# A change to a kernel

A Trainium2 kernel in raw Bass. Each change is traced through the code before it is run; then its result is given, and at the end why.

## The inputs

From the reference program:

~~~python
D_MODEL = 1024
BATCH = 1
SEQ = 256
DEPTH = 1
GRID_W = 64
CTX_LEN = 256
D_MIX = D_MODEL
D_FOURIER = D_MIX // 4
FOURIER_GROUPS = 4
D_FG = D_FOURIER // FOURIER_GROUPS
HEAD_DIM = 64
NA_HEADS = (D_MIX // 2) // HEAD_DIM
D_NA = NA_HEADS * HEAD_DIM
D_CONV = D_MIX - D_FOURIER - D_NA
CONV_WIDTH = 3
D_IN_PROJ = D_FOURIER + 3 * D_NA + 3 * D_CONV
NA_KH = 8
NA_KW = 16
NA_QB = 16
NA_KB = 32
N_GROUPS = 4
EXPERTS_PER_GROUP = 8
N_EXPERTS = N_GROUPS * EXPERTS_PER_GROUP
TOP_K = 2
D_EXPERT = 512
EPS = 1e-6
NEG_INF = -1e30
DEPTH_2 = 4
N_HEADS = D_MODEL // HEAD_DIM
SWA_KV_HEADS = max(1, N_HEADS // 8)
N_MIXERS = 3
SB_BLOCK = 128
MOBA_BLOCK = 256
MOBA_TOPK = 3
MOBA_QCHUNK = 16
SWA_WINDOW = 128
ROPE_THETA = 10000.0
D_FF = -(-8 * D_MODEL // (3 * 256)) * 256
_drawn_inputs = setup_inputs
def setup_inputs(seed=0):
    out = dict(first_inputs(seed))
    for name, value in second_inputs(seed + 1).items():
        if name != "x":
            out[name + "_2"] = value
    return out
def setup_inputs(seed=0):
    import zlib
    import numpy as np
    out = dict(_drawn_inputs(seed))
    spreads = {}
    factors = {'norm2': 2.68,
     'rpb': 8.0,
     'b_rg': 8.0,
     'b_re': 5.396,
     'norm_gain_2': 4.065,
     'moba_qk_gain_2': 8.0,
     'swa_qk_gain_2': 8.0,
     'swa_sinks_2': 200.0}
    for name, (base, spread) in spreads.items():
        noise = np.random.default_rng([zlib.crc32(name.encode()), seed]).standard_normal(out[name].shape)
        drawn = base * np.exp(spread * noise) if base else spread * noise
        out[name] = __import__('jax').numpy.asarray(drawn.astype(out[name].dtype))
    for name, factor in factors.items():
        out[name] = (out[name] * factor).astype(out[name].dtype)
    return out
~~~

## The kernel

This version passes the check below. Parts that the changes do not touch are left out, as marked.

~~~python
from contextlib import ExitStack
import numpy as np
import concourse.bass as bass
from concourse import mybir
F32 = mybir.dt.float32
F32R = mybir.dt.float32r
ALU = mybir.AluOpType
ACT = mybir.ActivationFunctionType
AX = mybir.AxisListType
P = 128
D = 1024
KT = D // P
T = 256
# ... lines 14 to 21 left out
PAIRS = D // (2 * HD)
# ... lines 23 to 30 left out
RING = 3
SLOT = 4096
# ... lines 33 to 36 left out
KINDS = ("sb", "moba", "swa", "sb")
SPLIT = ("sb", "moba")
CONST = {}
# ... lines 40 to 63 left out
FIRST = {}
_at = 0
for _name, _n, _ in PHASES:
    FIRST[_name] = _at
    _at += _n
def build(nc, ins, out):
    layers = range(LAYERS)
    ctx = ExitStack()
    with ctx:
# ... lines 73 to 91 left out
        work = sb("work", [P, 3, 4 * 2 * T])
# ... lines 93 to 115 left out
        bank = [ctx.enter_context(nc.psum_tensor(f"bank{i}", [P, 512], F32)) for i in range(8)]
# ... lines 117 to 161 left out
        part = split_views([as_parts(f"ring{s}", [P, SLOT]) for s in range(RING)],
# ... lines 163 to 174 left out
        mix_hi, mix_lo = tiles_at("work", KT, 2 * KT * T), tiles_at("mixT", KT)
        w_out_hi = [nc.alloc_sbuf_tensor_at("w_out_hi0", [P, KT, P], F32R, offset=offset["const_sb"] + 4 * CONST["dft"][0]),
                    nc.alloc_sbuf_tensor_at("w_out_hi1", [P, KT, P], F32R, offset=offset["gact0"])]
        w_out_hi = [t[:, :, :] for t in w_out_hi] + part["whi"][0:2]
        first_gu_hi = [nc.alloc_sbuf_tensor_at(f"first_gu_hi{f}", [P, KT, P], F32R, offset=offset[n])[:, :, :] for f, n in enumerate(("qk", "qr"))]
        second_gu_hi = [nc.alloc_sbuf_tensor_at(f"second_gu_hi{f}", [P, KT, P], F32R, offset=offset["work"] + 4 * (2 * KT * T + f * KT * P))[:, :, :]
                        for f in range(2)]
        gained_hi, gained_lo = tiles_at("work", KT), tiles_at("work", KT, KT * T)
# ... lines 183 to 202 left out
        used = [sem(f"used{s}") for s in range(RING)]
# ... lines 204 to 210 left out
        ada_used, ada_taken, mods_taken = sem("ada_used"), sem("ada_taken"), sem("mods_taken")
# ... lines 212 to 216 left out
        y_done, x_done = sem("y_done"), sem("x_done")
# ... lines 218 to 222 left out
        sk = {n: sem("sb_" + n) for n in (
            "qk_ready", "v_ready", "scores", "zm_ready", "spread", "ln", "sp_ready", "sp_high", "sp_low", "suffix",
            "w_ready", "a_ready", "o_done", "o_ready")}
        sf = {n: sem("sf_" + n) for n in (
            "qk_proj", "squared", "ssum", "ln", "rinv", "qn_ready", "rope", "rot", "qr_ready", "v_ready", "scores",
            "s_ready", "mx", "m_ready", "sink_in", "e_ready", "rs", "p_ready", "t_done", "pt_act", "pt_dve",
            "o_done", "o_ready")}
# ... lines 230 to 238 left out
        attn_hi, attn_lo, o_low, piece_used = (sem(n) for n in ("attn_hi", "attn_lo", "o_low", "piece_used"))
# ... lines 240 to 250 left out
        def wait_used(eng, n, r=0):
            eng.wait_ge(used[n % RING], n // RING + 1 + r)
# ... lines 253 to 274 left out
        def moe_branches(eng, expert, packed, before=None, last=None, rest=None):
# ... lines 276 to 310 left out
        GROUP = 3
# ... lines 312 to 319 left out
        def paired(i):
            return PAIRED + i
# ... lines 322 to 354 left out
        def out_splits(layer):
            return piece_splits(layer) + PIECES * (KINDS[layer] in SPLIT)
# ... lines 357 to 455 left out
        def _(pool):
# ... lines 457 to 470 left out
            pool.wait_ge(na["s_ready"], 2 * NA_PAIRS)
# ... lines 472 to 476 left out
            def turn(g):
                n = 4 * len(chunks_of(g))
                pool.wait_ge(ada_taken, g + 1)
# ... lines 480 to 503 left out
        def _(pe):
# ... lines 505 to 538 left out
            def split_product(dst, w, x, start, stop, shared=False):
                for a, b in ((0, 0), (0, 1), (1, 0)):
                    m = mm(dst, w[a], x[b], start=start and (a, b) == (0, 0), stop=stop and a == 1, skip_group_check=shared)
                return m
            def wide_product(dst, w, x, start, stop):
                high_product(dst, w[0], x, start)
                return low_product(dst, w[1], x, stop)
            def high_product(dst, w, x, start):
                mm(dst[:, :], w, both(*x), start=start, stop=False)
            def low_product(dst, w, x, stop):
                return mm(dst[:, 0:T], w, x[0], start=False, stop=stop)
            def chunk3(n, cols):
                return slot(n)[:, 0:KT * cols].rearrange("p (k n) -> p k n", k=KT)
            def spread_row():
                pe.wait_ge(pool_made, 3)
                pe.wait_ge(x_done, KT * 2 + 4)
# ... lines 555 to 585 stand in the diff
                c = d // 4
                n = FIRST["out_0"] + c
                b, at = MIX_TILES[d]
                cols = slice(d % 4 * P, (d % 4 + 1) * P)
                for step in range(k0, k1):
                    k = MIX_ORDER[step]
                    if d % 4 == 0 and step % 2 == 0:
                        pe.wait_ge(attn_lo, 3 * NA_PAIRS + 4 * c + step // 2 + 1)
# ... lines 594 to 598 left out
                    m = split_product(bank[b][:, at:at + T], (w_hi_k, part["w_gu"](n, d % 4)[:, k, :]), (mixed_hi[k], mix_lo[:, k, :]),
# ... lines 600 to 617 left out
            def ada(n, dst, r=0):
                wait_chunk(pe, n, r)
                four_tiles(dst, c_wide, chunk3(n, 512)).then_inc(used[n % RING], 1)
# ... lines 621 to 630 left out
            def group_rows(g, place, lo=0, hi=GROUP):
                for c, m in enumerate(chunks_of(g)):
                    if not lo <= c < hi:
                        continue
                    if m in SUMMED:
                        sum_rows(m, group_bank(place, c))
                        continue
                    wait_ada(pe, m)
                    four_tiles(group_bank(place, c), c2_wide, ada_buffer(m).rearrange("p (k n) -> p k n", k=KT)).then_inc(
                        spare_used if m == SPARE else ada_used, 1)
# ... lines 641 to 659 left out
            project(bank[1][:, T:2 * T], chunk3(n, 512), 384, hT).then_inc(used[n % RING], 1)
# ... lines 661 to 669 left out
            project(bank[3][:, T:2 * T], chunk3(n, 512), 384, hT).then_inc(used[n % RING], 1)
# ... lines 671 to 678 left out
            def pair_project(dst, x, j, tokens, ready=None):
                pe.wait_ge(attn_lo, 3 * j + x + 1)
# ... lines 681 to 701 left out
            def na_pair(j, first, last):
# ... lines 703 to 720 left out
                if not last:
                    pair_project(bank[1][:, T:2 * T], 2, j, ctx_parts).then_inc(used[n0 % RING], 1)
# ... lines 723 to 731 left out
                if not last:
# ... lines 733 to 740 left out
                    else:
                        pe.wait_ge(na["s_ready"], 2 * j)
# ... lines 743 to 754 left out
            for d in range(KT):
                m = mix_out(d, KT - 1, KT)
                if d in (1, 5, 6):
                    m.then_inc(y_done, 1)
                elif d % 4 == 3:
                    m.then_inc(used[(FIRST["out_0"] + d // 4) % RING], 1)
# ... lines 761 to 846 left out
            def expert(e, h, p):
                pe.wait_ge(comb_sel, e + 1)
                mm(bank[3][:, 0:T], cst("ones")[0:E, :], comb_e[:, 0:T], start=True, stop=True).then_inc(comb_bc, 1)
                w_gu = [expert_chunk(c, h, p).rearrange("p (k n) -> p k n", k=4) for c in range(2)]
# ... lines 851 to 878 left out
            def rest():
                norm_twice()
                for i in layers:
                    if i == 0:
                        pe.wait_ge(ada_taken, 1)
# ... lines 884 to 888 left out
                    def sb_values(c):
                        for kk in range(4):
# ... lines 891 to 893 left out
                            pe.wait_ge(attn_lo, piece_splits(i) + p + 1)
# ... lines 895 to 902 left out
                            m.then_inc(piece_used if kk < 3 else used[piece_chunk(i, p) % RING], 1)
                    def sb_queries(j):
                        for f in range(2):
# ... lines 906 to 908 left out
                            pe.wait_ge(attn_lo, piece_splits(i) + p + 1)
# ... lines 910 to 912 left out
                            m.then_inc(piece_used if p % 4 < 3 else used[piece_chunk(i, p) % RING], 1)
                    def sb_output(j):
                        pe.wait_ge(sk["a_ready"], base + j + 1)
                        if j == 0:
                            pe.wait_ge(sk["v_ready"], 4 * (split_before(i) + 1))
                        else:
                            pe.wait_ge(o_low, PAIRS * i + j)
                        for kt in range(TT):
                            (a, b), (c, d) = tri(kt)
                            for h in range(2):
                                m = mm(bank[3][64 * h:64 * h + 64, a:b], vv_all[:, kt, P * j + 64 * h:P * j + 64 * h + 64], probT_l[:, h, c:d],
                                       start=kt == 0, stop=kt == TT - 1, skip_group_check=True)
                        m.then_inc(sk["o_done"], 1)
                    def sb_suffix(j):
                        pe.wait_ge(sk["sp_low"], base + j + 1)
# ... lines 928 to 932 left out
                        m.then_inc(sk["suffix"], 1)
                    def sb_scores(j):
                        if j == 0:
                            pe.wait_ge(sk["v_ready"], 4 * (split_before(i) + 1))
                        else:
                            pe.wait_ge(sk["zm_ready"], base + j)
                        pe.wait_ge(sk["qk_ready"], base + j + 1)
# ... lines 940 to 943 left out
                        m.then_inc(sk["scores"], 1)
                    def sb():
                        for c in range(2):
                            sb_values(c)
                        for j in range(PAIRS):
                            if i == 0 and j == PAIRS - 2:
                                group_rows(2, "step")
                            sb_queries(j)
                            if j >= 2:
                                sb_output(j - 2)
                            sb_scores(j)
                            if i == 0 and j == 1:
                                pe.wait_ge(ada_taken, 2)
                            if j >= 1:
                                sb_suffix(j - 1)
                            if j == 0:
                                if i == 0:
                                    group_rows(1, "attn", 1)
# ... lines 962 to 968 stand in the diff
                        lo = part["w_piece"](piece_chunk(i, p), p % 4).rearrange("p (k n) -> p k n", k=KT)
                        pe.wait_ge(attn_lo, piece_splits(i) + p + 1)
                        if f == 0 and g > 0:
                            pe.wait_ge(sf["qn_ready"], 4 * (g - 1) + 2 * x + 2)
                        elif f == 0 and x == 1:
                            pe.wait_ge(sk["v_ready"], 4 * split_before(i) + 2)
                        for k in range(KT):
                            m = split_product(bank[x][:, f * T:(f + 1) * T], (hi[:, k, :], lo[:, k, :]),
                                              (part["xsq"][:, k, :], part["hT"][:, k, :]), k == 0, k == KT - 1)
                        m.then_inc(piece_used if p % 4 < 3 else used[piece_chunk(i, p) % RING], 1)
# ... lines 979 to 983 left out
                    def moba_scores(g):
                        pe.wait_ge(sf["qr_ready"], 2 * g + 2)
                        if g == 0:
                            pe.wait_ge(sk["v_ready"], 4 * (split_before(i) + 1))
# ... lines 988 to 995 left out
                    def moba_turn(j):
                        pe.wait_ge(sf["p_ready"], j + 1)
                        for h in range(2):
                            c = j % 2 * 2 + h
                            for at in range(0, TRI, P):
                                m = nc.tensor.transpose(bank[4 + c][:, at:at + P], prob_l[:, c, at:at + P], cst("ident"))
                        m.then_inc(sf["t_done"], 1)
                    def moba_output(j):
                        pe.wait_ge(sf["pt_act"], j + 1)
                        if j > 0:
                            pe.wait_ge(o_low, PAIRS * i + j)
                        for kt in range(TT):
                            (a, b), (c, d) = tri(kt)
                            for h in range(2):
                                m = mm(bank[3][64 * h:64 * h + 64, a:b], vv_all[:, kt, P * j + 64 * h:P * j + 64 * h + 64], probT_l[:, h, c:d],
                                       start=kt == 0, stop=kt == TT - 1, skip_group_check=True)
                        m.then_inc(sf["o_done"], 1)
                    def moba():
# ... lines 1014 to 1017 left out
                        for g in range(FOURS):
# ... lines 1019 to 1021 left out
                            if g > 0:
                                moba_turn(2 * g - 2)
# ... lines 1024 to 1028 left out
                            if g > 0:
                                moba_output(2 * g - 2)
                                moba_turn(2 * g - 1)
                            if g < FOURS - 1:
                                moba_project(g + 1, 0, 1)
# ... lines 1034 to 1044 stand in the diff
                        w = chunk3(n, 3 * P)
                        project(bank[0][:, 0:T], w, 0, hT, x0)
                        project(bank[0][:, T:2 * T], w, P, hT).then_inc(sw["k_proj"], 1)
                        rows(bank[1][:, 0:T].rearrange("p (t n) -> p t n", t=TT), w, 2 * P, P, hT).then_inc(used[n % RING], 1)
                        pe.wait_ge(sw["squared"], 1)
                        mm(bank[2][:, :], cst("headones"), xsq[:, 0:2, :], start=True, stop=True).then_inc(sf["ssum"], 1)
                    def swa_query(j, k0, k1):
                        n = FIRST["qs"] + j // 4
                        if j % 4 == 0 and k0 == 0:
                            wait_chunk(pe, n)
                        w = chunk3(n, 512)
                        for k in range(k0, k1):
                            m = mm(bank[j % 2][:, 0:T], w[:, k, j % 4 * P:(j % 4 + 1) * P], hT[:, k, :], start=k == 0, stop=k == KT - 1)
                        if k1 == KT:
                            m.then_inc(used[n % RING] if j % 4 == 3 else sf["qk_proj"], 1)
# ... lines 1060 to 1078 left out
                    def swa_values(j):
                        pe.wait_ge(sf["pt_act"], base + j + 1)
                        pe.wait_ge(sf["pt_dve"], j + 1)
                        if j > 0:
                            pe.wait_ge(o_low, PAIRS * i + j)
                        for kt in range(TT):
                            (a, b), (c, d) = tri(kt)
                            for h in range(2):
                                m = mm(bank[3][64 * h:64 * h + 64, a:b], vv[:, kt, 64 * group(j):64 * group(j) + 64], probT_l[:, h, c:d],
                                       start=kt == 0, stop=kt == TT - 1, skip_group_check=True)
                        m.then_inc(sf["o_done"], 1)
                    def swa():
# ... lines 1091 to 1095 left out
                        swa_square_sum(0)
                        pe.wait_ge(sf["v_ready"], 1)
                        pe.wait_ge(sw["k_ready"], 1)
# ... lines 1099 to 1106 stand in the diff
                                swa_query(j, KT // 2, KT)
# ... lines 1108 to 1128 stand in the diff
                        for f in range(4):
                            pe.wait_ge(gu_sum, 4 * (GU * i + step - 1) + f + 1)
                            pe.wait_ge(w_hi, 4 * split_count(i, step) + f + 1)
                            for k in range(KT):
                                high_product(bank[f], gu_hi(step, f)[:, k, :], (part["xsq"][:, k, :], part["hT"][:, k, :]), k == 0)
                            pe.wait_ge(w_lo, 4 * split_count(i, step) + f + 1)
                            for k in range(KT):
                                m = low_product(bank[f], part["w_gu"](n, f)[:, k, :], (part["xsq"][:, k, :], part["hT"][:, k, :]), k == KT - 1)
                            m.then_inc(tile_done if f < 3 else used[n % RING], 1)
                    def first_w(f, k):
                        return gu_hi(0, f)[:, k, :], part["w_gu"](n0, f)[:, k, :]
# ... lines 1140 to 1143 left out
                    def gained_gate():
                        pe.wait_ge(x_done, KT * (2 + 2 * i) + 5)
                        pe.wait_ge(w_lo, 4 * split_count(i, 0) + 1)
                        for k in range(KT):
# ... lines 1148 to 1152 left out
                            m = split_product(bank[5][:, 0:T], first_w(0, k), (gained_hi[:, k, :], gained_lo[:, k, :]), k == 0, k == KT - 1, True)
                        m.then_inc(tile_done, 1)
                    def first_gate_up():
                        pe.wait_ge(w_lo, 4 * split_count(i, 0) + 4)
                        for k in range(KT):
                            pe.wait_ge(h_lo, split_norms(i, True) + KT + k + 1)
                            for f in range(1, 4):
                                m = wide_product(bank[f], first_w(f, k), (part["xsq"][:, k, :], part["hT"][:, k, :]), k == 0, k == KT - 1)
                                if k == KT - 1:
                                    m.then_inc(tile_done if f < 3 else used[n0 % RING], 1)
# ... lines 1163 to 1167 left out
                    def down(step, r):
# ... lines 1169 to 1172 left out
                        for f in range(4):
                            def operands(k):
                                at = (k - parts[f]) * P
                                return (part["whd"][f][:, at:at + P], part["w_down"](n, f)[:, at:at + P],
# ... lines 1177 to 1191 left out
                            m.then_inc(tile_done if f < 3 else used[n % RING], 1)
# ... lines 1193 to 1196 left out
        def _(act):
# ... lines 1198 to 1204 left out
            def norm(e, src, ready, out_t, g, shift, between=None, high=None, early=None, middle=None, mods=2):
# ... lines 1206 to 1218 left out
                for k in range(KT):
# ... lines 1220 to 1222 left out
                    if high is not None:
                        A(part["xsq"][:, k, :], xn[:, k, :], ACT.Identity, bias=shift(k)).then_inc(h_hi, 1)
# ... lines 1225 to 1231 left out
            def group_out(g, place):
# ... lines 1233 to 1236 left out
                m.then_inc(ada_taken, 1)
# ... lines 1238 to 1264 left out
            def cast_pair(j, x):
# ... lines 1266 to 1269 left out
                copy(w_pair_hi[x].rearrange("p k n -> p (k n)"), w_pair[x]).then_inc(attn_hi, 1)
            def cast_out(c, p):
                if c == 1:
                    wait_chunk(act, FIRST["out_0"] + 1)
                elif p == 2:
                    wait_chunk(act, FIRST["out_0"])
                elif p == 1:
                    act.wait_ge(na["k_landed"], 16 * (NA_PAIRS + 1))
                else:
                    act.wait_ge(na["q_landed"], 16 * (NA_PAIRS + 2))
                copy(out_hi[c][p], full["w_piece"](FIRST["out_0"] + c, p)).then_inc(attn_hi, 1)
# ... lines 1281 to 1299 left out
            def na_pair(j, first, last):
                if not first:
# ... lines 1302 to 1304 left out
                    m.then_inc(na["s_ready"], 1)
# ... lines 1306 to 1397 left out
            def spare_row():
                act.wait_ge(spare_used, 1)
                copy(row_out(3), four_of(group_bank("turn", 3))).then_inc(ada_taken, 1)
# ... lines 1401 to 1403 left out
            def cast_piece(i, p):
# ... lines 1405 to 1408 left out
                copy(piece_hi[p % 3], full["w_piece"](piece_chunk(i, p), p % 4)).then_inc(attn_hi, 1)
# ... lines 1410 to 1423 left out
            for k in range(KT):
                act.wait_ge(xn_ready, KT * 3 + k + 1)
                A(part["xsq"][:, k, :], xn[:, k, :], ACT.Identity, bias=mod[:, k:k + 1]).then_inc(h_hi, 1)
            for i in layers:
                if i > 0:
# ... lines 1429 to 1431 left out
                    split_h = KINDS[i] in SPLIT
# ... lines 1433 to 1435 left out
                def cast_out(c, f):
                    n = FIRST[f"out_{i + 1}"] + c
                    if f == 0:
                        wait_chunk(act, n)
                    copy(w_out_hi[f], full["w_gu"](n, f)).then_inc(attn_hi, 1)
                def sb():
# ... lines 1442 to 1447 left out
                    def exponent(j):
                        act.wait_ge(sk["w_ready"], base + j + 1)
                        A(probT_l[:, :, 0:TRI], prob_l[:, 2:4, 0:TRI], ACT.Exp).then_inc(sk["a_ready"], 1)
                    def mixed(j):
                        act.wait_ge(sk["o_done"], base + j + 1)
                        copy(mix_hi[:, j, :], bank[3][:, 0:T]).then_inc(sk["o_ready"], 1)
# ... lines 1454 to 1459 stand in the diff
                            act.wait_ge(sk["zm_ready"], base + j)
                            if j >= 2:
                                act.wait_ge(sk["suffix"], base + j - 1)
                            A(lne, zm[(j - 1) % 2], ACT.Abs).then_inc(sk["spread"], 1)
                            act.wait_ge(sk["spread"], 2 * (base + j) - 1)
                            A(lne, lne, ACT.Exp, scale=-1.0).then_inc(sk["spread"], 1)
                            act.wait_ge(sk["spread"], 2 * (base + j))
                            A(lne, lne, ACT.Ln, bias=1.0).then_inc(sk["ln"], 1)
                        if j >= 2:
                            exponent(j - 2)
                        if j >= 1:
                            act.wait_ge(sk["sp_ready"], base + j)
                            copy(sp_hi, soft_l[:, 2:4, :]).then_inc(sk["sp_high"], 1)
# ... lines 1473 to 1475 left out
                            cast_piece(i, V_PIECES + 2 * (j + 1) + 1)
                        if j < PAIRS:
                            wait_piece_used(act, i, V_PIECES + 2 * j + 1)
# ... lines 1479 to 1485 stand in the diff
                    mixed(PAIRS - 1)
                    cast_out(0, 2)
                    cast_out(0, 3)
# ... lines 1489 to 1505 left out
                def moba_taken(j):
                    act.wait_ge(sf["t_done"], j + 1)
                    for h in range(2):
                        m = copy(probT_l[:, h, 0:TRI], bank[4 + j % 2 * 2 + h][:, 0:TRI])
                    m.then_inc(sf["pt_act"], 1)
                def moba_high(j):
                    act.wait_ge(sf["o_done"], j + 1)
                    copy(mix_hi[:, j, :], bank[3][:, 0:T]).then_inc(sf["o_ready"], 1)
                def moba():
# ... lines 1515 to 1518 left out
                    for g in range(FOURS):
# ... lines 1520 to 1526 left out
                        if g > 0:
                            moba_taken(2 * g - 2)
# ... lines 1529 to 1531 left out
                        if g > 0:
                            moba_high(2 * g - 2)
                            moba_taken(2 * g - 1)
                        if g < FOURS - 1:
                            cast_piece(i, at + 6)
                            cast_piece(i, at + 7)
                            moba_square(g + 1, 0)
                        if g > 0:
# ... lines 1540 to 1550 stand in the diff
                    cast_out(0, 2)
                    cast_out(0, 3)
                def swa_inverse(n, cols, dst_ln, dst):
                    act.wait_ge(sf["ssum"], base + n)
                    A(dst_ln, cols, ACT.Ln, scale=1.0 / HD, bias=cst("eps")).then_inc(sf["ln"], 1)
# ... lines 1556 to 1572 left out
                def swa():
                    act.wait_ge(sw["k_proj"], 1)
                    copy(k_raw, bank[0][:, :])
                    A(xsq[:, 0:2, :], pair_of(bank[0]), ACT.Square).then_inc(sw["squared"], 1)
                    swa_inverse(1, pair_of(bank[2]), xn[:, 0:2, :], xn[:, 2:4, :])
# ... lines 1578 to 1590 stand in the diff
                            act.wait_ge(sf["t_done"], base + j - 1)
                            copy(probT_l[:, 0, 0:TRI], bank[6][:, 0:TRI]).then_inc(sf["pt_act"], 1)
                        if j < PAIRS:
# ... lines 1594 to 1596 left out
                    cast_out(0, 2)
                    cast_out(0, 3)
                if KINDS[i] == "swa":
                    swa()
                elif KINDS[i] == "sb":
                    sb()
                else:
                    moba()
                group_out(paired(i), "pairs")
                n0 = FIRST[f"gu_{i}"]
                n1 = FIRST[f"down_{i}"]
                def split(step, r, f, down=False):
# ... lines 1609 to 1614 left out
                    elif not down and step == 0:
                        act.wait_ge(y_done, 3 + 6 * i + (f + 2 if f > 1 else 1))
# ... lines 1617 to 1624 left out
                    copy(part["whd"][f] if down else gu_hi(step, f), (full["w_down"] if down else full["w_gu"])(n, f)).then_inc(w_hi, 1)
# ... lines 1626 to 1659 left out
                for f in range(4):
                    if f < 3:
                        act.wait_ge(y_done, 3 + 6 * i + f + 1)
                    else:
                        wait_used(act, FIRST[f"out_{i + 1}"])
# ... lines 1665 to 1685 left out
                for k in range(KT):
                    act.wait_ge(xn_ready, tiles_before(5 + 2 * i) + k + 1)
                    A(part["xsq"][:, k, :], xn[:, k, :], ACT.Identity, bias=shift2[:, k:k + 1]).then_inc(h_hi, 1)
# ... lines 1689 to 1695 left out
                def hidden(p):
                    act.wait_ge(ffn_hid, GU * i + p + 1)
                    copy(part["hid_hi"][p], hid[:, 2 * p:2 * p + 2, :]).then_inc(f_hi, 1)
# ... lines 1699 to 1721 left out
        def _(dve):
# ... lines 1723 to 1751 left out
            def update(c, f, n, a, g):
                mod = mods(a - 1)
                if f < 3:
                    dve.wait_ge(y_done, MIX_DONE + 6 * (a - 1) + 3 * c + f + 1)
# ... lines 1756 to 1798 left out
            def low_pair(j, x):
                dve.wait_ge(attn_hi, 3 * j + x + 1)
                V.tensor_tensor(w_pair_lo[x], w_pair[x], w_pair_hi[x].rearrange("p k n -> p (k n)").bitcast(F32), ALU.subtract).then_inc(attn_lo, 1)
# ... lines 1802 to 1819 left out
            def low_out(c, step):
                p = OUT_PIECES[step]
                dve.wait_ge(attn_hi, 3 * NA_PAIRS + 4 * c + step + 1)
                V.tensor_tensor(part["w_piece"](FIRST["out_0"] + c, p), full["w_piece"](FIRST["out_0"] + c, p), out_hi[c][p].bitcast(F32),
                                ALU.subtract).then_inc(attn_lo, 1)
            def low_mixed(j):
                if j == 2:
                    for k, hi, done in ((0, first_hi, 2), (6, conv_hi, 3)):
                        dve.wait_ge(h_hi, 2 * KT + done)
                        V.tensor_tensor(mix_lo[:, k:k + 2, :], mixT[:, k:k + 2, :], hi.bitcast(F32), ALU.subtract).then_inc(h_lo, 1)
                dve.wait_ge(h_hi, 2 * KT + j + (2 if j > 1 else 0))
                V.tensor_tensor(mix_lo[:, 1 + j, :], bank[3][:, 0:T], mixed_hi[1 + j].bitcast(F32), ALU.subtract).then_inc(h_lo, 1)
# ... lines 1832 to 1834 left out
            def ada_dots(j, q0, q1):
                for q in range(q0, q1):
# ... lines 1837 to 1841 left out
                    if q % 4 == 3:
                        m.then_inc(used[n % RING], 1)
            def na_pair(j, first, last):
                if not first:
# ... lines 1846 to 1849 left out
                    m.then_inc(na["s_ready"], 1)
                    dve.wait_ge(na["s_ready"], 2 * j)
# ... lines 1852 to 1895 left out
            for d, (b, at) in enumerate(((0, 0), (0, T), (2, 0), (2, T), (1, 0), (1, T), (6, 0), (7, 0))):
                if d == 2 or d == 7:
                    wait_used(dve, FIRST["out_0"] + d // 4)
                elif d in (0, 4, 6):
                    dve.wait_ge(y_done, d // 2 if d else 1)
# ... lines 1901 to 2043 left out
            def low_piece(i, p):
                dve.wait_ge(attn_hi, piece_splits(i) + p + 1)
                n = piece_chunk(i, p)
                V.tensor_tensor(part["w_piece"](n, p % 4), full["w_piece"](n, p % 4), piece_hi[p % 3].bitcast(F32), ALU.subtract).then_inc(attn_lo, 1)
# ... lines 2048 to 2059 left out
            for i in layers:
# ... lines 2061 to 2065 left out
                def low_out(c, f):
                    n = FIRST[f"out_{i + 1}"] + c
                    dve.wait_ge(attn_hi, out_splits(i) + 4 * c + f + 1)
                    V.tensor_tensor(part["w_gu"](n, f), full["w_gu"](n, f), w_out_hi[f][:, :, :].bitcast(F32),
                                    ALU.subtract).then_inc(attn_lo, 1)
                def low_mix(k, j, at):
                    dve.wait_ge(k["o_ready"], j)
                    V.tensor_tensor(mix_lo[:, at, :], bank[3][:, 0:T], mix_hi[:, at, :].bitcast(F32), ALU.subtract).then_inc(o_low, 1)
                def sb_taken(c):
                    wait_piece_used(dve, i, 4 * c + 3)
                    for t in range(TT):
                        V.tensor_copy(vv_all[:, t, 512 * c:512 * (c + 1)], bank[(1, 4)[c] + t][:, :]).then_inc(sk["v_ready"], 1)
                def sb():
# ... lines 2079 to 2084 left out
                    def weigh(j):
                        dve.wait_ge(sk["suffix"], base + j + 1)
                        for h in range(2):
                            m = V.tensor_tensor(prob_l[:, 2 + h, 0:TRI], zm[j % 2][:, h, :], bank[6 + h][:, 0:TRI], ALU.subtract)
                        m.then_inc(sk["w_ready"], 1)
                    for j in range(PAIRS + 1):
                        if j >= 1:
                            dve.wait_ge(sk["scores"], base + j)
                            for h in range(2):
                                m = V.scalar_tensor_tensor(zm[(j - 1) % 2][:, h, :], bank[4 + h][:, 0:TRI], SCALE, cst("mask_sb"), ALU.mult, ALU.add)
                            m.then_inc(sk["zm_ready"], 1)
# ... lines 2096 to 2103 left out
                        if j >= 1:
                            dve.wait_ge(sk["ln"], base + j)
                            V.scalar_tensor_tensor(soft_l[:, 2:4, 0:TRI], zm[(j - 1) % 2], 0.0, prob_l[:, 0:2, 0:TRI],
                                                   ALU.max, ALU.add).then_inc(sk["sp_ready"], 1)
# ... lines 2108 to 2111 left out
                        if j >= 1:
                            dve.wait_ge(sk["sp_high"], base + j)
                            V.tensor_tensor(sp_lo, soft_l[:, 2:4, :], sp_hi.bitcast(F32), ALU.subtract).then_inc(sk["sp_low"], 1)
# ... lines 2115 to 2144 left out
                def moba_maxima(j):
# ... lines 2146 to 2149 left out
                    m.then_inc(sf["s_ready"], 1)
                    dve.wait_ge(sf["s_ready"], j + 1)
# ... lines 2152 to 2155 left out
                def moba_scale(j):
                    r = j % 2
                    dve.wait_ge(sf["e_ready"], j + 1)
                    V.reciprocal(stat[:, 4 * r + 3, :], stat[:, 4 * r + 2, :]).then_inc(sf["rs"], 1)
                    dve.wait_ge(sf["rs"], j + 1)
                    for q, (a, b) in enumerate(((0, P), (P, TRI))):
                        m = V.tensor_tensor(prob_l[:, 2 * r:2 * r + 2, a:b], prob_l[:, 2 * r:2 * r + 2, a:b],
                                            stat[:, 4 * r + 3, q:4:2].unsqueeze(2).broadcast_to([P, 2, b - a]), ALU.mult)
                    m.then_inc(sf["p_ready"], 1)
                def moba():
# ... lines 2166 to 2172 left out
                    for g in range(FOURS):
                        at = V_PIECES + 4 * g
                        if g > 0:
                            moba_maxima(2 * g - 2)
                            moba_maxima(2 * g - 1)
                            moba_scale(2 * g - 2)
                        moba_rope(g, 0)
                        if g > 0:
                            moba_scale(2 * g - 1)
# ... lines 2182 to 2190 left out
                            low_mix(sf, 2 * g, 2 * g - 1)
                        if g < FOURS - 2:
                            low_piece(i, at + 8)
# ... lines 2194 to 2201 stand in the diff
                    low_out(0, 2)
                    low_out(0, 3)
                def swa_normed(j):
# ... lines 2205 to 2215 left out
                def swa_maxima(j):
# ... lines 2217 to 2219 left out
                    m.then_inc(sf["s_ready"], 1)
                    dve.wait_ge(sf["s_ready"], base + j + 1)
# ... lines 2222 to 2238 left out
                def swa():
# ... lines 2240 to 2254 left out
                    V.tensor_tensor(kr[:, :, :], xn[:, 4:6, :], xn[:, 6:8, :], ALU.add).then_inc(sw["k_ready"], 1)
                    dve.wait_ge(sw["k_ready"], 1)
                    swa_normed(0)
# ... lines 2258 to 2267 stand in the diff
                            swa_maxima(j - 1)
                        if j < PAIRS:
                            swa_normed(j)
# ... lines 2271 to 2273 left out
                    low_out(0, 1)
                    low_mix(sf, base + PAIRS, PAIRS - 1)
                    low_out(0, 2)
                    low_out(0, 3)
                if KINDS[i] == "swa":
                    swa()
                elif KINDS[i] == "sb":
                    sb()
                else:
                    moba()
# ... lines 2284 to 2287 left out
                def split(step, r, f, down=False):
                    dve.wait_ge(w_hi, 4 * split_count(i, step, down) + f + 1 + 4 * RING * r)
                    n = FIRST[f"down_{i}" if down else f"gu_{i}"] + step
                    if down:
                        m = V.tensor_tensor(part["w_down"](n, f), full["w_down"](n, f), part["whd"][f].bitcast(F32), ALU.subtract)
                    else:
                        m = V.tensor_tensor(part["w_gu"](n, f), full["w_gu"](n, f), gu_hi(step, f).bitcast(F32), ALU.subtract)
# ... lines 2295 to 2344 left out
                def hidden(p):
                    dve.wait_ge(f_hi, GU * i + p + 1)
                    two = slice(2 * p, 2 * p + 2)
                    V.tensor_tensor(part["hid"][:, two, :], hid[:, two, :], part["hid_hi"][p].bitcast(F32), ALU.subtract).then_inc(f_lo, 1)
# ... lines 2349 to 2409 left out
    sb = [k < q, k + P < q[:, P:]]
# ... lines 2411 to 2440 left out
def lay_out(a):
# ... lines 2442 to 2478 left out
    swa = f["swa_w_in_2"][0]
# ... lines 2480 to 2487 left out
            tiles = [[at + P * j + np.arange(P) for j in (2 * c, 2 * c + 1) for at in (0, D)] if kind == "sb" else
                     [at + 2 * P * c + x + half for at in (0, D) for x in (0, HD // 2)] for c in range(PAIRS // 2)]
# ... lines 2490 to 2510 left out
~~~

## The check

Each version is built for the chip and then run in the instruction-level simulator with its race detector on. The run must end, and the outputs must be finite and agree with the reference within bounds. A version can fail by a data race, a semaphore race, a deadlock, NaN or inf, wrong values, a read of memory that it has not written, or a refusal by the build. The simulator fills memory that was never written with NaN and refuses most reads of bytes that still belong to an earlier tile. The race detector takes semaphore waits and drains, with what follows from them, as order. Queue order serves between TensorE's matmuls and transposes, except in the row-tile case below; on another engine it does not order a compute instruction's write after an earlier compute instruction's read, whatever the distance. It also counts as data races, when nothing orders them, two engines on one PSUM bank and 32-partition quadrant, reads included; two matmuls from different row tiles of one tiling mode into one bank and quadrant; and two Pool instructions in which different Q7 cores both read or both write the same 16 partitions, the cores being counted from each operand's start partition. A wait on an engine's compute instruction covers its earlier compute instructions. Most reads of SBUF or PSUM bytes last written under another tensor's name are refused, padding included.

## Change 1, to the kernel above

~~~diff
--- before.py
+++ after.py
@@ -555,31 +555,37 @@
                 for c in range(2):
                     m = mm(bank[6 + c][:, :], cst("ones"), c2_spread[:, 512 * c:512 * (c + 1)], start=True, stop=True)
                 m.then_inc(row_made, 1)
-            def out_proj(i, last_output=None):
-                for c in range(2):
-                    n = FIRST[f"out_{i + 1}"] + c
-                    for f in range(4):
-                        if (c, f) == (1, 0):
-                            pe.wait_ge(ada_taken, paired(i) + 1)
-                        x = [(mix_hi[:, k, :], mix_lo[:, k, :]) for k in range(KT)]
-                        hi_k, lo_k = ([t[:, k, :] for k in range(KT)] for t in (w_out_hi[f], part["w_gu"](n, f)))
-                        if c == 0:
-                            pe.wait_ge(attn_hi, out_splits(i) + f + 1)
-                            for k in range(KT):
-                                if (f, k) == (0, KT - 1):
-                                    if last_output:
-                                        last_output()
-                                    pe.wait_ge(o_low, PAIRS * (i + 1))
-                                high_product(bank[4 + f], hi_k[k], x[k], k == 0)
-                        pe.wait_ge(attn_lo, out_splits(i) + 4 * c + f + 1)
-                        for k in range(KT):
-                            if c == 0:
-                                m = low_product(bank[4 + f], lo_k[k], x[k], k == KT - 1)
-                            else:
-                                m = split_product(bank[f][:, 0:T], (hi_k[k], lo_k[k]), x[k], k == 0, k == KT - 1)
-                        m.then_inc(y_done if f < 3 else used[n % RING], 1)
-                        if (i, c, f) == (0, 1, 1):
-                            spread_row()
+            def out_high(i, f, k0, k1):
+                pe.wait_ge(attn_hi, out_splits(i) + f + 1)
+                for k in range(k0, k1):
+                    pe.wait_ge(o_low, PAIRS * i + k + 1)
+                    high_product(bank[4 + f], w_out_hi[f][:, k, :], (mix_hi[:, k, :], mix_lo[:, k, :]), k == 0)
+            def out_low(i, f, k0, k1):
+                n = FIRST[f"out_{i + 1}"]
+                pe.wait_ge(attn_lo, out_splits(i) + f + 1)
+                for k in range(k0, k1):
+                    m = low_product(bank[4 + f], part["w_gu"](n, f)[:, k, :], (mix_hi[:, k, :], mix_lo[:, k, :]), k == KT - 1)
+                if k1 == KT:
+                    m.then_inc(y_done if f < 3 else used[n % RING], 1)
+            def out_proj(i):
+                out_high(i, 1, 0, KT - 1)
+                out_high(i, 0, KT - 1, KT)
+                out_low(i, 0, KT - 1, KT)
+                out_high(i, 1, KT - 1, KT)
+                out_low(i, 1, 0, KT)
+                for f in range(2, 4):
+                    out_high(i, f, 0, KT)
+                    out_low(i, f, 0, KT)
+                n = FIRST[f"out_{i + 1}"] + 1
+                pe.wait_ge(ada_taken, paired(i) + 1)
+                for f in range(4):
+                    pe.wait_ge(attn_lo, out_splits(i) + 4 + f + 1)
+                    for k in range(KT):
+                        m = split_product(bank[f][:, 0:T], (w_out_hi[f][:, k, :], part["w_gu"](n, f)[:, k, :]), (mix_hi[:, k, :], mix_lo[:, k, :]),
+                                          k == 0, k == KT - 1)
+                    m.then_inc(y_done if f < 3 else used[n % RING], 1)
+                    if (i, f) == (0, 1):
+                        spread_row()
             MIX_TILES = ((0, 0), (0, T), (2, 0), (2, T), (1, 0), (1, T), (6, 0), (7, 0))
             MIX_ORDER = (0, 1, 2, 3, 6, 7, 4, 5)
             def mix_out(d, k0, k1):
@@ -962,7 +968,12 @@
                         pe.wait_ge(ada_taken, paired(i))
                         group_rows(paired(i), "pairs")
                         sb_output(PAIRS - 2)
+                        pe.wait_ge(sk["zm_ready"], base + PAIRS)
+                        out_high(i, 0, 0, 3)
                         sb_suffix(PAIRS - 1)
+                        out_high(i, 0, 3, KT - 1)
+                        out_low(i, 0, 0, KT - 1)
+                        sb_output(PAIRS - 1)
                     def moba_project(g, x, f):
                         p = V_PIECES + 4 * g + 2 * x + f
                         hi = piece_hi[p % 3].rearrange("p (k n) -> p k n", k=KT)
@@ -1034,11 +1045,14 @@
                             if g > 0:
                                 moba_output(2 * g - 1)
                             moba_scores(g)
-                        group_rows(paired(i), "pairs", 0, 2)
+                        group_rows(paired(i), "pairs")
                         moba_turn(PAIRS - 2)
-                        group_rows(paired(i), "pairs", 2)
+                        moba_turn(PAIRS - 1)
                         moba_output(PAIRS - 2)
-                        moba_turn(PAIRS - 1)
+                        out_high(i, 0, 0, 4)
+                        moba_output(PAIRS - 1)
+                        out_high(i, 0, 4, KT - 1)
+                        out_low(i, 0, 0, KT - 1)
                     def swa_keys():
                         n = FIRST["kv"]
                         wait_chunk(pe, n)
@@ -1099,8 +1113,12 @@
                         for j in range(1, PAIRS + 2):
                             if j < PAIRS:
                                 swa_query(j, 0, KT // 2)
+                            if j == PAIRS:
+                                group_rows(paired(i), "pairs", 0, 1)
                             if j <= PAIRS:
                                 swa_rotate(j - 1)
+                            if j == PAIRS + 1:
+                                group_rows(paired(i), "pairs", 1)
                             if j >= 3:
                                 swa_values(j - 3)
                             if j < PAIRS:
@@ -1108,21 +1126,22 @@
                             if j <= PAIRS:
                                 swa_scores(j - 1)
                             if j == PAIRS + 1:
-                                group_rows(paired(i), "pairs", 1)
+                                pe.wait_ge(sf["s_ready"], base + PAIRS)
+                                out_high(i, 0, 0, KT - 2)
                             if j >= 2:
                                 swa_turn(j - 2)
-                            if j == PAIRS:
-                                group_rows(paired(i), "pairs", 0, 1)
                             if j < PAIRS:
                                 swa_square_sum(j)
+                        out_high(i, 0, KT - 2, KT - 1)
+                        out_low(i, 0, 0, KT - 1)
+                        swa_values(PAIRS - 1)
                     if KINDS[i] == "swa":
                         swa()
                     elif KINDS[i] == "sb":
                         sb()
                     else:
                         moba()
-                    pe.wait_ge(o_low, PAIRS * (i + 1) - 1)
-                    out_proj(i, {"sb": lambda: sb_output(PAIRS - 1), "swa": lambda: swa_values(PAIRS - 1), "moba": lambda: moba_output(PAIRS - 1)}[KINDS[i]])
+                    out_proj(i)
                     n0 = FIRST[f"gu_{i}"]
                     def gate_up(step):
                         n = n0 + step
@@ -1454,6 +1473,8 @@
                     for j in range(PAIRS + 1):
                         if j >= 3:
                             mixed(j - 3)
+                        if j == PAIRS:
+                            cast_out(0, 0)
                         if j < PAIRS - 1:
                             cast_piece(i, V_PIECES + 2 * (j + 1))
                         if j >= 1:
@@ -1479,7 +1500,6 @@
                             copy(qk[:, :], bank[0][:, :]).then_inc(sk["qk_ready"], 1)
                         if i == 0 and j == PAIRS - 2:
                             group_out(2, "step")
-                    cast_out(0, 0)
                     mixed(PAIRS - 2)
                     cast_out(0, 1)
                     exponent(PAIRS - 1)
@@ -1540,11 +1560,11 @@
                             moba_high(2 * g - 1)
                         if g < FOURS - 2:
                             cast_piece(i, at + 8)
+                    cast_out(0, 0)
+                    cast_out(0, 1)
                     moba_exp(PAIRS - 2)
-                    cast_out(0, 0)
                     moba_exp(PAIRS - 1)
                     moba_taken(PAIRS - 2)
-                    cast_out(0, 1)
                     moba_high(PAIRS - 2)
                     moba_taken(PAIRS - 1)
                     moba_high(PAIRS - 1)
@@ -1578,13 +1598,11 @@
                     swa_raw(0)
                     swa_inverse(2, bank[2][:, 0:T], xn[:, 0, :], xn[:, 2, :])
                     for j in range(1, PAIRS + 3):
-                        if j == PAIRS + 1:
-                            cast_out(0, 0)
                         if j >= 3:
                             act.wait_ge(sf["o_done"], base + j - 2)
                             copy(mix_hi[:, j - 3, :], bank[3][:, 0:T]).then_inc(sf["o_ready"], 1)
-                        if j == PAIRS + 1:
-                            cast_out(0, 1)
+                        if j in (PAIRS, PAIRS + 1):
+                            cast_out(0, j - PAIRS)
                         if j < PAIRS:
                             swa_raw(j)
                         if 2 <= j < PAIRS + 2:
@@ -2194,8 +2212,8 @@
                     moba_maxima(PAIRS - 2)
                     moba_maxima(PAIRS - 1)
                     moba_scale(PAIRS - 2)
+                    moba_scale(PAIRS - 1)
                     low_out(0, 0)
-                    moba_scale(PAIRS - 1)
                     low_mix(sf, PAIRS - 1, PAIRS - 2)
                     low_out(0, 1)
                     low_mix(sf, PAIRS, PAIRS - 1)
@@ -2258,10 +2276,10 @@
                     for j in range(1, PAIRS + 2):
                         if j <= PAIRS:
                             swa_turned(j - 1)
+                        if j == PAIRS + 1:
+                            low_out(0, 0)
                         if j >= 2:
                             swa_scale(j - 2)
-                        if j == PAIRS + 1:
-                            low_out(0, 0)
                         if j >= 3:
                             low_mix(sf, base + j - 2, j - 3)
                         if j <= PAIRS:
~~~

### Trace

1. The diff in order.
   - PE `out_proj`: split into `out_high` and `out_low` (banks 4..7, `w_out_hi`, `mix_hi`/`mix_lo`; waits `attn_hi`, `o_low`, `attn_lo`). c=1 stays on banks 0..3.
   - PE `sb`: bank-4 products around `sb_suffix(7)`, then `sb_output(7)`.
   - PE `moba`: whole "pairs" group first, `moba_turn(7)` before `moba_output(6)`, bank-4 products around `moba_output(7)`.
   - PE `swa`: group chunk 0 before `swa_rotate(7)`, chunks 1.. before `swa_values(6)`, bank-4 products around `swa_turn(7)`.
   - PE call: the old wait and lambda go.
   - ACT: `cast_out(0, 0)` earlier in `sb` and `swa`; both first casts earlier in `moba`.
   - DVE: `moba_scale(7)` before `low_out(0, 0)`; in `swa`, `low_out(0, 0)` before `swa_scale(7)`.

2. Arithmetic of the split. KT = 8 and PAIRS = 1024/128 = 8. For f=0 the pieces give high k=0..6, low 0..6, high 7, low 7. Only k=0 has `start`; only low k=7 has `stop`. f=1 gets high 0..6, high 7, low 0..7; f=2 and 3 get 0..7 each. Could a start elsewhere wipe bank 4's open sum? By the Trainium skill's PSUM page, `first_mm` clears one bank over the written quadrants. `sb_suffix` goes to banks 6/7 (DVE reads `bank[6 + h]`), the outputs to bank 3, the late turns to 6/7, and f=1 to bank 5. Bank 4 sees no other start in these windows. The increment is under `if k1 == KT`, so `y_done` gets three and `used` one for c=0, as before.

3. Data for each k. `out_high` waits `o_low >= 8*i+k+1`. DVE's `low_mix` increments after it waited `o_ready`, which ACT raised after writing `mix_hi`. So both halves of tile k are written. `out_low` follows the matching `out_high` on PE every time. The weights are covered by `attn_hi` out_splits+f+1 and `attn_lo` out_splits+f+1.

4. `sb`, bank 4. Scores of pair 7 are read by DVE with `zm[(j - 1) % 2][:, h, :], bank[4 + h]`, then `zm_ready` rises. PE waits `zm_ready >= base+8` before the first product, so banks 4 and 5 are both free, including for the full-row products after the scores. Banks 6/7: `weigh(7)` reads them, then `w_ready`, `exponent(7)`, `a_ready`; `sb_output(7)` waits `a_ready`, and f=2 follows.

5. `sb`, could the waits close a cycle? PE after `sb_output(6)` needs `attn_hi` for f=0. ACT at j=8 does `mixed(5)`, needing `o_done` base+6 from `sb_output(5)`, issued at PE j=7; then `cast_out(0, 0)`, needing only its chunk. `o_low` 1..3 follow from older outputs. `sb_suffix(7)` then needs `sp_low`, reached by ACT's `sp_high` in the same trip, with `suffix` base+7 from `sb_suffix(6)`. High k=6 needs `o_low` 8i+7: `mixed(6)` needs `sb_output(6)`, already issued. `out_low` needs DVE's `low_out(0, 0)`; its place in the `sb` tail is left out and unchanged. A cycle would need it to stand behind `low_mix` of pair 7; the printed `swa` and `moba` tails put it ahead of that.

6. The cast's chunk. The ring has 3 slots, so out chunk 0 takes the slot of chunk n-3. In `swa` that is `kv`, released early; in `sb` and `moba`, a piece chunk two before the last. All of these are projected before the moved casts, so the load is not held by later PE work. The DMA queue's own lines are left out.

7. Where the moved casts land. `w_out_hi[0]` lies in the constants at "dft". Could it cover `mask_sb`, which DVE may still read now that the `sb` cast precedes ACT's `zm_ready` wait? Layer 0 casts there and layer 3 reads `mask_sb` again, as do the later kinds with their constants, so an overlap would already spoil the mask unless it were reloaded. Could the slot be shared with `piece_hi`? At ACT j=8 the `o_done` of `sb_output(5)` covers earlier PE work, and `sb_queries(7)` precedes it. In `moba`, `moba_high(5)` likewise follows the last projection. `w_out_hi[1]` is at `gact0`; no printed attention line names it, and the allocation lines are left out.

8. `moba`, turns and banks. `moba_turn(6)` writes banks 4/5, `moba_turn(7)` banks 6/7 after `p_ready` 8, which comes after the maxima read those scores. ACT does both casts, `moba_exp(6)`, `moba_exp(7)`, `moba_taken(6)`; DVE does both scales, then `low_out`. So `p_ready` 8 does not depend on `moba_output(6)`. `probT_l`: `moba_taken(7)` follows `moba_high(6)`, which waits `o_done` 7, so `moba_output(6)` has read it. Bank 4: `moba_output(6)` waits `pt_act` 7, raised after both copies from banks 4/5. The products come after. Banks 6/7 are freed by `pt_act` 8 in `moba_output(7)`.

9. `moba`, order of waits. `moba_output(7)` needs `o_low` 8i+7. DVE gives it after `low_out(0, 0)`, which needs only the early cast; then `low_mix` of pair 6 needs `moba_high(6)`. High k=4..6 and the low part use values already forced. No cycle.

10. `swa`, bank 4. Before the products PE waits `s_ready >= base+8`, raised by `swa_maxima(7)` at DVE j=8. ACT and DVE copy the turns from bank 6 and its partner, so scores are not there. At PE j=9: `swa_values(6)`; products k=0..5 need `o_low` 8i+6, from DVE j=8 (pair 5), and `attn_hi` from ACT j=8. Then `swa_turn(7)` needs `swa_scale(7)`, now behind `low_out(0, 0)`, whose cast is done at ACT j=8. k=6 needs `o_low` 8i+7: ACT j=9 takes pair 6 after `swa_values(6)`. The wait chain closes. `swa_values(7)` waits `pt_act` and `pt_dve`, freeing 6/7 for f=2, 3.

11. `swa`, group chunk 0 before `swa_rotate(7)`. Is its bank still read, or overwritten by that rotate? The map `group_bank("pairs", c)` and the rotate's destination are left out. If chunk c lies in bank c, bank 0 last held query 6, whose consumers precede the `qr_ready` wait of the pair-6 scores. The rotate of j-1 stands between the two halves of `swa_query(j)`, an open sum in bank j%2, so it cannot start in that bank; at j=8 that excludes bank 0 by the same pattern. Chunks 1.. come after the pair-7 scores, whose operand required the rotate and square sum to be consumed. A race is possible only under another mapping.

12. c=1 and consumers. Bank 3 is read by ACT and DVE for pair 7; `o_low` 8(i+1) is waited at k=7 before c=1. Banks 0..2 are guarded by `ada_taken` paired(i)+1, kept. ACT refills `w_out_hi[f]` after `y_done` 3+6i+f+1 for f < 3 and after `used` of the out chunk for f=3, which still follow both products of f. `spread_row` keeps its place after c=1, f=1.

13. Weighing. The riskiest new access is the early product into bank 4; `pe.wait_ge(sk["zm_ready"], base + PAIRS)`, `pt_act` in `moba_output(6)` and `pe.wait_ge(sf["s_ready"], base + PAIRS)` close it. What remains open are the unseen group bank map, the `gact0` lifetime and the `sb` tail on DVE. The printed lines show no fault, so a pass is forecast.

Verdict before the run: it passes the check (chance of passing: 83 in 100).

### Result

The version passed the check. It also gave the right result on a Trainium2 chip.

## Why change 1 passed

A near version failed with a data race:

~~~text
RaceCondition: Single-core race (core 0)
WRITE(work) without proper synchronization with prior op READ(work) which is PE instruction #5900, but this WRITE is only synchronized with PE instructions through #5897.
Prior Instruction I-5568 :  PE Matmult out=[dt.float32@bank3_set+128:[[512, 64], [1, 128]]] in=[dt.float32@work_set+3328:[[6144, 128], [1, 128]], dt.float32@xn_set+1792:[[2048, 128], [1, 64]]] start_tensor_calc=False stop_tensor_calc=True tile_size=(128, 64) tile_position=(0, 0) 
Current Instruction I-21640 : ACT TensorCopy wait:S[sf_t_done]>=8 out=[dt.float32@work_set+3072:[[6144, 128], [1, 384]]] in=[dt.float32@bank6_set:[[512, 128], [1, 384]]] 
~~~

From that version to this one:

~~~diff
--- before.py
+++ after.py
@@ -1566,6 +1566,6 @@
                     moba_exp(PAIRS - 1)
                     moba_taken(PAIRS - 2)
+                    moba_high(PAIRS - 2)
                     moba_taken(PAIRS - 1)
-                    moba_high(PAIRS - 2)
                     moba_high(PAIRS - 1)
                     cast_out(0, 2)
~~~

The place easiest to break is `probT_l` in the `moba` tail. PE now runs `moba_turn(PAIRS - 1)` before `moba_output(PAIRS - 2)`. The wait `sf["t_done"]` >= 8 in `moba_taken(7)` therefore no longer covers `moba_output(6)`, which still reads `probT_l`. In the version before the change that output preceded the turn on PE, so the same wait covered it, and `moba_high(6)` came first on ACT too.

What keeps this version right is ACT's order: `moba_high(PAIRS - 2)` runs `act.wait_ge(sf["o_done"], j + 1)`, that is 7, before `moba_taken(PAIRS - 1)` overwrites `probT_l`.

The near version swapped those two lines. Its message shows it: the ACT copy from bank 6 carries only `S[sf_t_done]>=8` and writes `work_set+3072`, 384 long. The PE matmul #5900 into bank 3 reads `work_set+3328`, which is element 256 of that row, the second key tile. An output has four matmuls, and #5900 is the third (kt=1, h=0). Order reaching only #5897 thus ends just before `moba_output(6)`.

The rule, from the check as stated and the message: a semaphore wait on an engine's compute instruction covers its earlier compute instructions, not later ones, so a write after a read on another engine needs a wait that includes the read.

The trace in hindsight. Step 8 decided it: "`moba_taken(7)` follows `moba_high(6)`, which waits `o_done` 7, so `moba_output(6)` has read it". The near run's race is exactly what that line prevents. Step 13 named the bank-4 products as the riskiest access and left `probT_l` out of its ranking. Steps 5, 6, 7 and 11 rested partly on left-out lines: the DVE `sb` tail, the chunk loads, the `gact0` lifetime and the `group_bank` map. The simulator pass settles those doubts for the checker, and the chip gave the right result for this run.

To carry over. When a producer on one engine is moved ahead of an earlier reader, recheck each write that relied on the producer's semaphore to cover that reader, and find the separate wait that now does.
